# A change to a kernel

A Trainium2 kernel in Tile. Each change is traced through the code before it is run; then its result is given, and at the end why.

## The inputs

From the reference program:

~~~python
D_MODEL = 2048
BATCH = 1
SEQ = 512
DEPTH = 1
HG_HEADS = 8
HG_DK = 128
HG_DV = 128
HG_FDIM = HG_HEADS * HG_DK
HG_WIDTH = HG_HEADS * HG_DV
HG_CHUNK = 64
NSA_HEADS = 16
NSA_KV = 4
NSA_HG = NSA_HEADS // NSA_KV
HEAD_DIM = 128
NSA_WIDTH = NSA_HEADS * HEAD_DIM
NSA_KVW = NSA_KV * HEAD_DIM
CMP_LEN = 32
CMP_STRIDE = 16
CMP_HIDDEN = 512
SEL_LEN = 64
SEL_TOPK = 16
WINDOW = 512
Q_BLOCK = 128
ROPE_THETA = 500000.0
ROT_DIM = HEAD_DIM // 4
EPS = 1e-6
IN_SPLITS = (HG_FDIM, HG_FDIM, HG_WIDTH, HG_WIDTH,
             NSA_WIDTH,
             NSA_KVW, NSA_KVW, NSA_KVW, NSA_KVW, NSA_KVW, NSA_KVW,
             3 * NSA_HEADS, NSA_WIDTH,
             2 * D_MODEL)
IN_COLS = sum(IN_SPLITS)
kernel_name = "hgrn2_nsa_gated_hybrid"
_first_inputs = setup_inputs
_narrow_inputs = setup_inputs
~~~

The reference program's inputs, by name, type and shape:

~~~text
x: float32 [1, 512, 2048]
norm_w: float32 [1, 2048]
w_in: float32 [1, 2048, 15408]
hg_lb_logits: float32 [2, 1024]
hg_norm_w: float32 [1, 128]
cmp_k_pos: float32 [1, 32, 128]
cmp_k_w1: float32 [1, 4096, 512]
cmp_k_b1: float32 [1, 512]
cmp_k_w2: float32 [1, 512, 128]
cmp_v_pos: float32 [1, 32, 128]
cmp_v_w1: float32 [1, 4096, 512]
cmp_v_b1: float32 [1, 512]
cmp_v_w2: float32 [1, 512, 128]
w_branch_hg: float32 [1, 1024, 2048]
w_branch_nsa: float32 [1, 2048, 2048]
w_out: float32 [1, 2048, 2048]
final_norm_w: float32 [2048]
~~~

## The kernel

This version passes the check below. Parts that the changes do not touch are left out, as marked.

~~~python
from contextlib import ExitStack
import numpy as np
import concourse.bass as bass
import concourse.tile as tile
from concourse import mybir
F32 = mybir.dt.float32
F32R = mybir.dt.float32r
U8 = mybir.dt.uint8
AF = mybir.ActivationFunctionType
OP = mybir.AluOpType
AX = mybir.AxisListType
P = 128
S = 512
D = 2048
KD = D // P
NG = 26
HG = 8
GROUPS = 4
HPG = 4
DH = 128
CLEN = 32
CSTR = 16
NC = 31
CH = 512
ROT = 32
THETA = 500000.0
EPS = 1e-6
NEG = -1e30
SCALE = DH ** -0.5
C_HQ, C_HF, C_HI, C_HZ = 0, 1024, 2048, 3072
C_Q = 4096
C_KC, C_VC, C_KS, C_VS, C_KW, C_VW = 6144, 6656, 7168, 7680, 8192, 8704
C_G = 9216
C_Z = 9264
C_M = 11312
LEVELS = (2, 4, 8, 16)
R_LB, R_HGW, R_KB, R_VB, R_KP, R_VP, N_ROWS = 0, 16, 17, 21, 25, 57, 89
N_MASK = len(LEVELS) * 64 + 64 + 128
CF_ID, CF_CAUSAL, CF_CADD, CF_CMUL, CF_COS, CF_SIN, CF_N = 0, 128, 640, 768, 896, 1408, 1920
# ... lines 40 to 65 left out
def body(tc, a, out):
    nc = tc.nc
    w_in = a["w_in"]
    def pool(name, **kw):
        return tc.tile_pool(name=name, bufs=1, **kw)
# ... lines 71 to 73 left out
    wp = top.enter_context(pool("w"))
    pp = top.enter_context(pool("ps", space=bass.MemoryType.PSUM))
    PS = {"pj": 3, "sc": 2, "pt": 2, "po": 1}
    psum = lambda tag: pp.tile([P, S], F32, name=tag, bufs=PS[tag])
    bank = lambda: psum("pj")
    sbank = lambda: psum("sc")
    tbank = lambda: psum("pt")
    turn = {"n": 0}
    def lbank():
        turn["n"] += 1
        return psum(("sc", "pt")[turn["n"] % 2])
    ident = consts.tile([P, P], F32, name="ident")
    cm = consts.tile([P, N_MASK], U8, name="cm")
    sv = consts.tile([P, N_ROWS], F32, name="sv")
    lbt = consts.tile([P, HG], F32, name="lbt")
    omlb = consts.tile([P, HG], F32, name="omlb")
    nomlb = consts.tile([P, HG], F32, name="nomlb")
    ones = consts.tile([P, P], F32R, name="ones")
    epst = consts.tile([P, 1], F32, name="epst")
    ohg_d = dram.tile([HG, P, S], F32, name="ohg_d")
    ons_d = dram.tile([GROUPS * HPG, P, S], F32, name="ons_d")
    gat_d = dram.tile([2, KD, P, S], F32, name="gat_d")
    part_d = dram.tile([KD, P, S], F32, name="part_d")
    z_d = dram.tile([GROUPS * HPG, P, S], F32, name="z_d")
    def load_w(src, k0, nk, *cols, raw=None, hi=None, lo=None, urgent=True):
        wd = sum(n for _, n in cols)
        raw = raw or wp.tile([P, 1024], F32, name="wr", bufs=3)
        hi = hi or wp.tile([P, 1024], F32R, name="wh", bufs=2)
        lo = lo or wp.tile([P, 1024], F32R, name="wl", bufs=2)
        n = nk * wd
        v = lambda t: t[:, :n].rearrange("p (k c) -> p k c", k=nk)
        o = 0
        for c0, w in cols:
            nc.sync.dma_start(v(raw)[:, :, o:o + w],
                              src[k0 * P:(k0 + nk) * P, c0:c0 + w].rearrange("(k p) c -> p k c", p=P))
            o += w
        with tc.high_priority() if urgent else ExitStack():
            nc.scalar.copy(hi[:, :n], raw[:, :n])
            nc.vector.tensor_tensor(lo[:, :n], raw[:, :n], hi[:, :n].bitcast(F32), op=OP.subtract)
        return v(hi), v(lo)
    def split(hi, lo, src):
        nc.scalar.copy(hi, src)
        nc.vector.tensor_tensor(lo, src, hi.bitcast(F32), op=OP.subtract)
    def mm3(acc, lh, ll, rh, rl, start, stop, **kw):
        nc.tensor.matmul(acc, lhsT=lh, rhs=rh, start=start, stop=False, **kw)
        nc.tensor.matmul(acc, lhsT=lh, rhs=rl, start=False, stop=False, **kw)
        nc.tensor.matmul(acc, lhsT=ll, rhs=rh, start=False, stop=stop, **kw)
    def proj_units(acc, src, c0, ncol, xh, xl, nk):
        for k0 in range(0, nk, 8):
            wh, wl = load_w(src, k0, 8, (c0, ncol))
            for k in range(8):
                mm3(acc, wh[:, k], wl[:, k], xh[:, k0 + k], xl[:, k0 + k],
                    k0 + k == 0, k0 + k == nk - 1)
                yield
    def proj_v(vb, cols):
        for k0 in range(0, KD, 4):
            wh, wl = load_w(w_in, k0, 4, *cols)
            for k in range(4):
                for i in range(4):
                    kk = k0 + k
                    ts = slice(i * P, (i + 1) * P)
                    mm3(vb[i // 2][:, (i % 2) * 256:(i % 2) * 256 + 256], xh[:, kk, ts], xl[:, kk, ts],
                        wh[:, k], wl[:, k], kk == 0 and i % 2 == 0, kk == KD - 1, skip_group_check=True)
                    yield
    def merge_gates(n0, n1, pl, tag="mg"):
        for n in range(n0, n1):
            acc = bank()
            yield from proj_units(acc, w_in, C_M + n * P, P, xh, xl, KD)
            st = pl.tile([P, S], F32, name=tag, bufs=2)
            nc.scalar.activation(st, acc, AF.Sigmoid)
            nc.gpsimd.dma_start(gat_d[n // KD, n % KD], st)
    def z_units(n0, n1, pl, tag="mg"):
        for n in range(n0, n1):
            acc = bank()
            yield from proj_units(acc, w_in, C_Z + n * DH, DH, xh, xl, KD)
            st = pl.tile([P, S], F32, name=tag, bufs=2)
            nc.scalar.activation(st, acc, AF.Sigmoid)
            nc.vector.tensor_tensor(st, acc, st, op=OP.mult)
            nc.gpsimd.dma_start(z_d[n], st)
    def sevens(src, c_lo, c_hi, kh, side, chain, keeps, done):
        X, Y = chain
        s1, s2, s5 = keeps
        h = S // 2
        def block(r, c0):
            return src[r * kh * P:(r + 1) * kh * P, c0:c0 + P].rearrange("(k p) c -> p k c", p=P)
        v = lambda t: t[:, :kh * P].rearrange("p (k c) -> p k c", k=kh)
        def load(r, c0, dst=None):
            if dst is None:
                dst = wp.tile([P, 1024], F32, name="wr", bufs=3)
            nc.sync.dma_start(v(dst), block(r, c0))
            return dst
        def add(dst, r, c0):
            nc.gpsimd.dma_start(v(dst), block(r, c0), accum_op=OP.add)
        def parts(raw):
            hi, lo = (wp.tile([P, 1024], F32R, name=n, bufs=2) for n in ("wh", "wl"))
            with tc.high_priority():
                split(hi[:, :kh * P], lo[:, :kh * P], raw[:, :kh * P])
            return v(hi), v(lo)
        def product(acc, p, w, first):
            av = acc.rearrange("p (b t) -> p b t", b=2)
            for k in range(kh):
                x = side(p, k)
                nc.tensor.matmul(av, lhsT=w[0][:, k], rhs=x, start=first and k == 0, stop=False, skip_group_check=True)
                nc.tensor.matmul(av[:, 0], lhsT=w[1][:, k], rhs=x[:, 0], start=False, stop=k == kh - 1,
                                 skip_group_check=True)
                if k % 2:
                    yield
        load(0, c_lo, X)
        A = bank()
        w = parts(X)
        add(X, 0, c_hi)
        load(0, c_hi, Y)
        yield from product(A, 0, w, True)
        nc.scalar.copy(s1, A)
        B = bank()
        w = parts(X)
        add(Y, 1, c_hi)
        add(X, 1, c_hi)
        yield from product(B, 1, w, True)
        nc.scalar.copy(s5, B)
        b22 = load(1, c_hi)
        w, w2 = parts(X), parts(b22)
        add(X, 1, c_lo)
        yield from product(A, 2, w, False)
        nc.scalar.copy(s2, A)
        yield from product(B, 3, w2, False)
        nc.vector.tensor_tensor(s2, B, s2, op=OP.add)
        yield from product(A, 4, parts(Y), False)
        nc.vector.tensor_tensor(s5, A, s5, op=OP.add)
        b21 = load(1, c_lo)
        B = bank()
        yield from product(B, 5, parts(b21), True)
        nc.vector.tensor_tensor(s2[:, :h], s2[:, :h], s2[:, h:], op=OP.add)
        nc.vector.tensor_tensor(s2[:, h:], s5[:, :h], s5[:, h:], op=OP.add)
        nc.vector.tensor_tensor(s1, B, s1, op=OP.add)
        nc.vector.tensor_tensor(s1[:, :h], s1[:, :h], s1[:, h:], op=OP.add)
        yield from product(A, 6, parts(X), False)
        nc.scalar.copy(s5[:, :h], A[:, h:])
        nc.vector.tensor_tensor(s1[:, h:], A[:, :h], s5[:, :h], op=OP.add)
        done(s1, s2)
    def proj_t(*args):
        weave(proj_units(*args), 0)
    def weave(main, n_main, side=(), n_side=0):
        side = iter(side)
        done = 0
        for n, _ in enumerate(main):
            while done * n_main < n * n_side:
                next(side, None)
                done += 1
        for _ in side:
            pass
    xp = ExitStack()
    xpool = xp.enter_context(pool("x"))
    xhl = xpool.tile([P, 2, KD, S], F32R, name="xhl")
    xh, xl = xhl[:, 0], xhl[:, 1]
    gt = xpool.tile([P, 4, 48], F32, name="gt")
    hgp = ExitStack()
    vpool = hgp.enter_context(pool("hgv"))
    xtp = ExitStack()
    xtpool = xtp.enter_context(pool("xt"))
    xt = [xtpool.tile([P, D], F32, name="xt", bufs=4) for _ in range(4)]
    with pool("st_a") as sp:
        wu = []
        def load_x(i):
            for c in (0, D // 2):
                nc.sync.dma_start(xt[i][:, c:c + D // 2], a["x"][0, i * P:(i + 1) * P, c:c + D // 2])
        nwrow = xt[3][0:1, :]
        nc.sync.dma_start(nwrow, a["norm_w"])
        load_x(0)
        nc.scalar.dma_start(ident, a["cf"][:, CF_ID:CF_ID + P])
        nw = sp.tile([P, D], F32, name="nw")
        nc.gpsimd.partition_broadcast(nw, nwrow, channels=P)
        nc.vector.memset(epst, EPS)
        nc.vector.memset(ones.bitcast(F32), 1.0 / P)
        warm = sp.tile([P, 1], F32, name="warm")
        nc.scalar.activation(warm, epst, AF.Sqrt)
        ps = psum("po")
        for _ in range(23):
            nc.tensor.matmul(ps, lhsT=ones, rhs=ones[:, None, :].to_broadcast([P, 4, P]), start=True, stop=True)
        vt = vpool.tile([P, 4, 2, P], F32, name="vt", bufs=2)
        accs = []
        def load_first(k):
            wu.append(load_w(w_in, 4 * k, 4, (C_HI, 256), (C_G, 48), urgent=False,
                             raw=sp.tile([P, 4 * 304], F32, name="wraw", bufs=2),
                             hi=sp.tile([P, 4 * 304], F32R, name="wfh", bufs=4),
                             lo=sp.tile([P, 4 * 304], F32R, name="wfl", bufs=4)))
        def normalise(i):
            x = xt[i]
            ss = sp.tile([P, 2], F32, name="ss", bufs=4)
            h0, h1 = slice(0, D // 2), slice(D // 2, D)
            sq = sp.tile([P, D // 2], F32, name="sq", bufs=1)
            sq2 = sp.tile([P, D // 2], F32, name="sq2", bufs=1)
# ... lines 266 to 268 left out
            for k0 in (8, 12):
                c = slice(k0 * P, (k0 + 4) * P)
                nc.gpsimd.tensor_tensor(x[:, c], x[:, c], nw[:, c], op=OP.mult)
            nc.vector.tensor_tensor(ss[:, :1], ss[:, :1], ss[:, 1:], op=OP.add)
            nc.scalar.activation(ss[:, :1], ss[:, :1], AF.Sqrt, scale=1.0 / D, bias=epst)
            nc.vector.reciprocal(ss[:, :1], ss[:, :1])
            for k0 in range(0, KD, 4):
                c = slice(k0 * P, (k0 + 4) * P)
                if k0 < 8:
                    nc.vector.scalar_tensor_tensor(x[:, c], x[:, c], ss[:, :1], nw[:, c], op0=OP.mult, op1=OP.mult)
                else:
                    nc.vector.tensor_scalar(x[:, c], x[:, c], ss[:, :1], None, op0=OP.mult)
        def transposed(i, k0):
            ts = slice(i * P, (i + 1) * P)
            ps = lbank().rearrange("p (k t) -> p k t", k=4)
            for k in range(4):
                nc.tensor.transpose(ps[:, k], xt[i][:, (k0 + k) * P:(k0 + k + 1) * P], ident)
            split(xh[:, k0:k0 + 4, ts], xl[:, k0:k0 + 4, ts], ps)
        def first(i, k0):
            ts = slice(i * P, (i + 1) * P)
            wh, wl = wu[k0 // 4]
            for k in range(4):
                mm3(accs[i][:, :304], xh[:, k0 + k, ts], xl[:, k0 + k, ts], wh[:, k], wl[:, k],
                    k0 + k == 0, k0 + k == KD - 1)
        normalise(0)
        accs = [psum(t) for t in ("pj", "pj", "pj", "po")]
# ... lines 295 to 302 left out
        rows = sp.tile([N_ROWS, P], F32, name="rows")
        for r0, n, src in ((R_LB, 16, a["hg_lb_logits"].rearrange("o (r c) -> (o r) c", c=P)),
                           (R_HGW, 1, a["hg_norm_w"]),
                           (R_KB, 4, a["cmp_k_b1"].rearrange("o (r c) -> (o r) c", c=P)),
                           (R_VB, 4, a["cmp_v_b1"].rearrange("o (r c) -> (o r) c", c=P)),
                           (R_KP, CLEN, a["cmp_k_pos"][0]),
                           (R_VP, CLEN, a["cmp_v_pos"][0])):
            nc.sync.dma_start(rows[r0:r0 + n, :], src)
        cmf = sp.tile([P, N_MASK], F32, name="cmf")
        nc.sync.dma_start(cmf, a["cm"])
        for i in range(1, 4):
            normalise(i)
            for k0 in range(0, KD, 4):
                transposed(i, k0)
                first(i, k0)
        for i in range(4):
            nc.scalar.copy(vt[:, i].rearrange("p e c -> p (e c)"), accs[i][:, :256])
        for i in range(4):
            nc.scalar.activation(gt[:, i], accs[i][:, 256:304], AF.Sigmoid)
        nc.gpsimd.tensor_copy(cm, cmf)
        ps = lbank()
        nc.tensor.transpose(ps[:, :N_ROWS], rows, ident[:N_ROWS, :N_ROWS])
        nc.vector.tensor_copy(sv, ps[:, :N_ROWS])
        m = sp.tile([P, HG], F32, name="lm")
        e = sp.tile([P, 2, HG], F32, name="le")
# ... lines 328 to 331 left out
        nc.scalar.activation(e, e, AF.Exp)
        nc.vector.tensor_tensor(m, e[:, 0], e[:, 1], op=OP.add)
        nc.vector.reciprocal(m, m)
        nc.vector.tensor_tensor(lbt, e[:, 0], m, op=OP.mult)
        nc.vector.tensor_scalar(omlb, lbt, -1.0, 1.0, op0=OP.mult, op1=OP.add)
        nc.vector.tensor_scalar(nomlb, omlb, -1.0, None, op0=OP.mult)
    vts = {0: vt}
    def values(pr):
        vb = [bank() for _ in range(2)]
        yield from proj_v(vb, ((C_HI + pr * 256, 256),))
        v = vts[pr] = vpool.tile([P, 4, 2, P], F32, name="vt", bufs=2)
        for n in range(2):
            nc.scalar.copy(v[:, 2 * n:2 * n + 2].rearrange("p j e c -> p (j e c)"), vb[n])
    with pool("mg") as mp:
        sx = mp.tile([P, 2, 4, 8, 256], F32R, name="sx")
        H = D // 2
        def sums():
            for t in range(2):
                b = xt[2 + t]
                nc.vector.tensor_tensor(b[:, H:], b[:, H:], b[:, :H], op=OP.subtract)
            for t in range(2):
                b, u = xt[2 + t], xt[t]
                nc.vector.tensor_tensor(b[:, :H], u[:, :H], b[:, :H], op=OP.subtract)
            for t in range(2):
                b, u = xt[2 + t], xt[t]
                nc.vector.scalar_tensor_tensor(u[:, :H], u[:, :H], -1.0, b[:, H:], op0=OP.mult, op1=OP.subtract)
            for t in range(2):
                u = xt[t]
                nc.vector.scalar_tensor_tensor(u[:, H:], u[:, H:], -1.0, u[:, :H], op0=OP.mult, op1=OP.subtract)
            for n, (i0, c0) in enumerate(((2, H), (0, 0), (0, H), (2, 0))):
                for t in range(2):
                    for k0 in (0, 4):
                        ps = lbank().rearrange("p (k t) -> p k t", k=4)
                        for k in range(4):
                            c = c0 + (k0 + k) * P
                            nc.tensor.transpose(ps[:, k], xt[i0 + t][:, c:c + P], ident)
                        ts = slice(t * P, (t + 1) * P)
                        split(sx[:, 0, n, k0:k0 + 4, ts], sx[:, 1, n, k0:k0 + 4, ts], ps)
                        yield
        weave(values(1), 64, sums(), 16)
        def xside(p, k):
            if p in (1, 2, 3, 4):
                return sx[:, :, p - 1, k]
            k, t = {0: (k, 0), 5: (8 + k, 0), 6: (8 + k, 1)}[p]
            return xhl[:, :, k, t * 256:(t + 1) * 256]
        kept = xtpool.tile([P, 4, S], F32, name="xt", bufs=4)
        for n in range(0, NG, 2):
            w = xtpool.tile([P, 2, 1024], F32, name="xt", bufs=4)
            s2 = mp.tile([P, S], F32, name="s2", bufs=2)
            m = n // 2 % 2
            def gates(lo, hi):
                for o, v, sign in ((0, lo, 1.0), (1, hi, -1.0)):
                    nc.scalar.activation(v, v, AF.Sigmoid, scale=sign)
                    nc.gpsimd.dma_start(gat_d[(n + o) // KD, (n + o) % KD], v)
            for _ in sevens(w_in, C_M + n * P, C_M + (n + 1) * P, 8, xside, (w[:, 0], w[:, 1]),
                            (kept[:, m], s2, kept[:, 2 + m]), gates):
                pass
    xtp.close()
    with pool("hg") as hp:
        hgw = sv[:, R_HGW:R_HGW + 1]
        heads = {}
        odd = lambda v: v.rearrange("p j (n two) -> p j n two", two=2)[:, :, :, 1]
        tiles = lambda v: v.rearrange("p (j t) -> p j t", j=4)
        def hg_proj(head):
            pr, e = divmod(head, 2)
            if pr > 1 and not e:
                yield from values(pr)
            pq = bank()
            yield from proj_units(pq, w_in, C_HQ + head * P, P, xh, xl, KD)
            qf = hp.tile([P, 4, 192], F32, name="qf", bufs=2)
            nc.scalar.copy(qf[:, :, 0:P], tiles(pq))
            pz = bank()
            yield from proj_units(pz, w_in, C_HZ + head * P, P, xh, xl, KD)
            pf = bank()
            yield from proj_units(pf, w_in, C_HF + head * P, P, xh, xl, KD)
            sg = hp.tile([P, S], F32, name="sg", bufs=2)
            zs = hp.tile([P, S], F32, name="zs", bufs=2)
            nc.scalar.activation(zs, pz, AF.Sigmoid)
            nc.scalar.activation(sg, pf, AF.Sigmoid)
            nc.vector.tensor_tensor(zs, pz, zs, op=OP.mult)
            heads[head] = sg, qf, zs
        def hg_core(head):
            sg, qf, zs = heads[head]
            vt, e = vts[head // 2], head % 2
            q = qf[:, :, 0:P]
            kt = hp.tile([P, S], F32, name="kt", bufs=2)
            pre = hp.tile([P, S], F32, name="pre", bufs=2)
            suf = hp.tile([P, S], F32, name="suf", bufs=2)
            nc.vector.tensor_scalar(kt, sg, nomlb[:, head:head + 1], omlb[:, head:head + 1],
                                    op0=OP.mult, op1=OP.add)
            nc.vector.tensor_scalar(pre, sg, omlb[:, head:head + 1], lbt[:, head:head + 1],
# ... lines 423 to 425 left out
            ad = hp.tile([P, 4, P], F32, name="ad", bufs=2)
# ... lines 427 to 430 left out
            def grow(h):
                w = h // 2
                half = lambda v: v.rearrange("p (n two w) -> p n two w", two=2, w=w)
                pv, fv = half(pre), half(suf)
                whole = lambda v: v[:, :, w - 1:w].to_broadcast([P, S // h, w])
                nc.gpsimd.tensor_tensor(fv[:, :, 0], fv[:, :, 0], whole(pv[:, :, 1]), op=OP.mult)
                nc.vector.tensor_tensor(pv[:, :, 1], pv[:, :, 1], whole(pv[:, :, 0]), op=OP.mult)
            def decayed(h):
                grow(h)
                half = lambda v: v.rearrange("p (n two h) -> p n two h", two=2, h=h)
                up = lambda v: v.rearrange("p j (m two h) -> p j m two h", two=2, h=h)[:, :, :, 1]
                qk = hp.tile([P, S], F32, name="qk", bufs=3)
                nc.gpsimd.tensor_tensor(half(qk)[:, :, 0], half(kt)[:, :, 0], half(suf)[:, :, 0], op=OP.mult)
                nc.vector.tensor_tensor(up(tiles(qk)), up(q), up(tiles(pre)), op=OP.mult)
                return qk
# ... lines 446 to 485 left out
            kd = hp.tile([P, 3 * P], F32, name="kd", bufs=2)
            qd = hp.tile([P, 3, P], F32, name="qd", bufs=2)
# ... lines 488 to 498 left out
            kn = hp.tile([P, 3 * P], F32, name="kn", bufs=2)
# ... lines 500 to 503 left out
            st = hp.tile([P, 3, P], F32, name="st", bufs=2)
# ... lines 505 to 515 left out
            for j in range(4):
                c = slice(j * P, (j + 1) * P)
                nc.tensor.matmul(po[:, c], lhsT=vt[:, j, e], rhs=ad[:, j], start=True, stop=j == 0)
                if j:
                    nc.tensor.matmul(po[:, c], lhsT=st[:, j - 1], rhs=qd[:, j - 1], start=False, stop=True)
            ow = hp.tile([P, S], F32, name="ow", bufs=2)
            ob = hp.tile([P, S], F32, name="ob", bufs=2)
            nc.scalar.activation(ob, po, AF.Square)
            nc.scalar.copy(ow, po)
            sh = hp.tile([P, S], F32R, name="sh", bufs=1)
            sl = hp.tile([P, S], F32R, name="sl", bufs=1)
            split(sh, sl, ob)
            yield
            yield
            pm = lbank()
            nc.tensor.matmul(pm, lhsT=ones, rhs=sh, start=True, stop=False)
            nc.tensor.matmul(pm, lhsT=ones, rhs=sl, start=False, stop=True)
            nc.scalar.activation(ob, pm, AF.Sqrt, bias=epst)
            nc.vector.reciprocal(ob, ob)
            nc.vector.scalar_tensor_tensor(ow, ow, hgw, ob, op0=OP.mult, op1=OP.mult)
            nc.vector.tensor_tensor(ow, ow, zs, op=OP.mult)
            nc.gpsimd.dma_start(ohg_d[head], ow)
        weave(hg_proj(0), 0)
        for head in range(HG - 1):
            weave(hg_proj(head + 1), 112 if head in (3, 5) else 48, hg_core(head), 17)
        weave(z_units(0, 3, hp), 48, hg_core(HG - 1), 17)
    hgp.close()
    nsa = ExitStack()
    ap = nsa.enter_context(pool("nsa"))
    cf = ap.tile([P, CF_COS - CF_CAUSAL], F32, name="cf")
    rope = ap.tile([ROT, 2 * S], F32, name="rope")
# ... lines 547 to 549 left out
    kcz = [ap.tile([P, GROUPS, 224], F32R, name=n) for n in ("kczh", "kczl")]
    vc_d = dram.tile([124, DH], F32, name="vc_d")
    def roped(ap, acc, dst):
        sh = ap.tile([ROT, S], F32, name="rsh", bufs=1)
        nc.scalar.copy(dst, acc)
        nc.vector.stream_shuffle(sh, dst[:ROT], mask=list(range(16, 32)) + list(range(16)))
        nc.gpsimd.tensor_tensor(sh, sh, sin, op=OP.mult)
        nc.vector.tensor_tensor(dst[:ROT], dst[:ROT], cos, op=OP.mult)
        nc.vector.tensor_tensor(dst[:ROT], dst[:ROT], sh, op=OP.add)
    with pool("cp") as cp:
        raws = []
        for c0 in (C_KC, C_VC):
            raw = cp.tile([P, GROUPS, S], F32, name="craw", bufs=2)
            raws.append(raw)
            for g in range(GROUPS):
                acc = bank()
                proj_t(acc, w_in, c0 + g * DH, DH, xh, xl, KD)
                if c0 == C_KC:
                    roped(cp, acc, raw[:, g])
                else:
                    nc.scalar.copy(raw[:, g], acc)
        og = [cp.tile([P, HG, S], F32R, name=n) for n in ("ogh", "ogl")]
        for h in range(0, HG, 2):
            raw = wp.tile([P, 1024], F32, name="wr", bufs=3)
            nc.sync.dma_start(raw.rearrange("p (h s) -> p h s", h=2), ohg_d[h:h + 2].rearrange("h p s -> p h s"))
            f = lambda t: t[:, h:h + 2].rearrange("p h s -> p (h s)")
            split(f(og[0]), f(og[1]), raw)
        def y_hg():
            for c in range(KD):
                acc = bank()
                yield from proj_units(acc, a["w_branch_hg"], c * P, P, og[0], og[1], HG)
                g = cp.tile([P, S], F32, name="mg", bufs=2)
                nc.scalar.dma_start(g, gat_d[0, c])
                nc.vector.tensor_tensor(g, acc, g, op=OP.mult)
                nc.gpsimd.dma_start(part_d[c], g)
        def both():
            yield from z_units(3, 8, cp)
            yield from y_hg()
        fill = both()
        for b in range(2):
            nc.vector.memset(kcz[b].bitcast(F32), 0.0)
        for b, (w1, w2, pos0, b0) in enumerate(((a["cmp_k_w1"], a["cmp_k_w2"], R_KP, R_KB),
                                                (a["cmp_v_w1"], a["cmp_v_w2"], R_VP, R_VB))):
            w2t = cp.tile([P, 4, DH], F32, name="w2t")
            nc.scalar.dma_start(w2t, w2.rearrange("(n p) c -> p n c", p=P))
            view = raws[b].rearrange("p g (c b) -> p b g c", b=CSTR)
            acc = sbank()
            for l0 in range(0, CLEN, 8):
                fr = cp.tile([P, 8, GROUPS, NC], F32, name="fr", bufs=1)
                fh = cp.tile([P, 8, GROUPS * NC], F32R, name="fh", bufs=2)
                fl = cp.tile([P, 8, GROUPS * NC], F32R, name="fl", bufs=2)
                sh, b1 = divmod(l0, CSTR)
                nc.vector.tensor_tensor(fr, view[:, b1:b1 + 8, :, sh:sh + NC],
                                        sv[:, pos0 + l0:pos0 + l0 + 8, None, None].to_broadcast([P, 8, GROUPS, NC]),
                                        op=OP.add)
                split(fh.rearrange("p l c -> p (l c)"), fl.rearrange("p l c -> p (l c)"),
                      fr.rearrange("p l g c -> p (l g c)"))
                for l in range(0, 8, 2):
                    for _ in range(6 + l // 2 % 2):
                        next(fill, None)
                    wh, wl = load_w(w1, l0 + l, 2, (0, CH), hi=cp.tile([P, 1024], F32R, name="ch", bufs=2),
                                    lo=cp.tile([P, 1024], F32R, name="cl", bufs=2))
                    for n in range(2):
                        mm3(acc[:124], fh[:, l + n], fl[:, l + n], wh[:, n], wl[:, n],
                            l0 + l + n == 0, l0 + l + n == CLEN - 1)
            hs = cp.tile([124, CH], F32, name="hs")
            nc.scalar.copy(hs, acc[:124])
            ps = tbank()
            for n in range(4):
                nc.tensor.transpose(ps[:, n * 124:(n + 1) * 124], hs[:, n * P:(n + 1) * P], ident[:124, :124])
            ht = cp.tile([P, 4, 124], F32, name="ht")
            for n in range(4):
# ... lines 622 to 624 left out
            if b == 0:
                for n in range(4):
                    nc.tensor.matmul(ps[:, :124], lhsT=w2t[:, n], rhs=ht[:, n], start=n == 0, stop=n == 3)
                pv = ps[:, :124].rearrange("p (g c) -> p g c", g=GROUPS)
                split(kcz[0][:, :, 96:96 + NC], kcz[1][:, :, 96:96 + NC], pv)
            else:
                for n in range(4):
                    nc.tensor.matmul(ps[:124, :DH], lhsT=ht[:, n], rhs=w2t[:, n], start=n == 0, stop=n == 3)
                vs = cp.tile([124, DH], F32, name="vs")
                nc.scalar.copy(vs, ps[:124, :DH])
                nc.gpsimd.dma_start(vc_d, vs)
        for _ in fill:
            pass
    ap = nsa.enter_context(pool("at"))
# ... lines 639 to 641 left out
    def nsa_proj(g):
        vb = [bank() for _ in range(2)]
        yield from proj_v(vb, ((C_VS + g * DH, DH), (C_VW + g * DH, DH)))
        vh = ap.tile([P, 4, 2, DH], F32R, name="vh", bufs=2)
        vl = ap.tile([P, 4, 2, DH], F32R, name="vl", bufs=2)
        for n in range(2):
            f = lambda t: t[:, 2 * n:2 * n + 2].rearrange("p j e c -> p (j e c)")
            split(f(vh), f(vl), vb[n])
        q = []
        for h in range(HPG):
            acc = bank()
            yield from proj_units(acc, w_in, C_Q + (g * HPG + h) * DH, DH, xh, xl, KD)
            raw = ap.tile([P, S], F32, name="raw", bufs=2)
            roped(ap, acc, raw)
            qh = ap.tile([P, S], F32R, name="qh", bufs=4)
            ql = ap.tile([P, S], F32R, name="ql", bufs=4)
            split(qh, ql, raw)
            q.append((qh, ql))
        kh = ap.tile([P, 2, S], F32R, name="kh", bufs=1)
        kl = ap.tile([P, 2, S], F32R, name="kl", bufs=1)
        for b, c0 in enumerate((C_KS, C_KW)):
            acc = bank()
            yield from proj_units(acc, w_in, c0 + g * DH, DH, xh, xl, KD)
            raw = ap.tile([P, S], F32, name="raw", bufs=2)
            roped(ap, acc, raw)
            split(kh[:, b], kl[:, b], raw)
        groups[g] = vh, vl, q, kh, kl
    def nsa_core(g):
        vh, vl, q, kh, kl = groups[g]
        vcz = [ap.tile([P, HPG, DH], F32R, name=n) for n in ("vczh", "vczl")]
        raw = ap.tile([P, S], F32, name="raw", bufs=2)
# ... lines 673 to 680 left out
        cs = ap.tile([P, S], F32, name="pc", bufs=1)
# ... lines 682 to 689 left out
        pc = ap.tile([P, S], F32, name="pc", bufs=1)
        st = ap.tile([P, 16], F32, name="cst", bufs=2)
# ... lines 692 to 703 left out
        ph = ap.tile([P, S], F32R, name="pch", bufs=1)
        pl = ap.tile([P, S], F32R, name="pcl", bufs=1)
        def cmp_t():
            ps = tbank()
            for i in range(4):
                nc.tensor.transpose(ps[:, i * P:(i + 1) * P], pc[:, i * P:(i + 1) * P], ident)
            split(ph, pl, ps)
        yield
        p3h = ap.tile([P, 2, HPG, P], F32R, name="p3h")
        p3l = ap.tile([P, 2, HPG, P], F32R, name="p3l")
        o3 = ap.tile([P, HPG, P], F32, name="o3")
        for h in range(HPG):
            qh, ql = q[h]
            sc = {}
            for i in (3, 2, 1, 0):
                n = (i + 1) * P
                qs = slice(i * P, n)
                s = sc[i] = ap.tile([P, 2, n], F32, name=f"s{i}", bufs=1)
                mx = ap.tile([P, 2], F32, name="mx", bufs=4)
                sm = ap.tile([P, 2], F32, name="sm", bufs=4)
# ... lines 724 to 752 left out
            pend = None
            def pv_mm(parts, hi, lo, last):
                for n, (j, b) in enumerate(parts):
                    w = slice(n * (4 - j) * P, (n + 1) * (4 - j) * P)
                    mm3(po[:, j * P:], vh[:, j, b], vl[:, j, b], hi[:, w], lo[:, w], False, last)
            for parts in (((3, 0), (3, 1)), ((2, 0), (2, 1)), ((1, 0),), ((0, 0),), ((1, 1),), ((0, 1),)):
# ... lines 759 to 767 left out
                else:
                    hi = ap.tile([P, o], F32R, name=f"pth{o}", bufs=o // 256)
                    lo = ap.tile([P, o], F32R, name=f"ptl{o}", bufs=o // 256)
                    split(hi, lo, ps[:, :o])
                    if pend:
                        pv_mm(*pend, False)
                    pend = (parts, hi, lo)
                yield
            pv_mm(*pend, True)
            ow = ap.tile([P, 384], F32, name="ow", bufs=2)
            nc.vector.tensor_copy(ow, po[:, :384])
            nc.scalar.copy(o3[:, h], po[:, 384:])
            nc.gpsimd.dma_start(ons_d[g * HPG + h][:, :384], ow)
            yield
        ps = sbank()
        for b in range(2):
            f = lambda t: t[:, b].rearrange("p h q -> p (h q)")
            mm3(ps, vh[:, 3, b], vl[:, 3, b], f(p3h), f(p3l), b == 0, b == 1)
        f = lambda t: t.rearrange("p h q -> p (h q)")
        nc.vector.tensor_tensor(f(o3), ps, f(o3), op=OP.add)
        nc.gpsimd.dma_start(ons_d[g * HPG:(g + 1) * HPG, :, 384:].rearrange("h p q -> p h q"), o3)
        yield
    weave(nsa_proj(0), 0)
    for g in range(GROUPS - 1):
        weave(nsa_proj(g + 1), 156, nsa_core(g), 48)
    weave(z_units(8, 16, ap, "raw"), 112, nsa_core(GROUPS - 1), 48)
    nsa.close()
    with pool("br") as bp:
        on = [bp.tile([P, 16, S], F32R, name=n) for n in ("onh", "onl")]
        fill = merge_gates(NG, 32, bp)
        for _ in range(20):
            next(fill)
        for h in range(0, 16, 2):
            raw, zr = (bp.tile([P, 1024], F32, name=n, bufs=3) for n in ("raw", "zr"))
            for d, src in ((raw, ons_d), (zr, z_d)):
                nc.sync.dma_start(d.rearrange("p (h s) -> p h s", h=2), src[h:h + 2].rearrange("h p s -> p h s"))
            nc.vector.tensor_tensor(raw, raw, zr, op=OP.mult)
            f = lambda t: t[:, h:h + 2].rearrange("p h s -> p (h s)")
            split(f(on[0]), f(on[1]), raw)
            for _ in range(8):
                next(fill, None)
        for _ in fill:
            pass
        mhl = xpool.tile([P, 2, KD, S], F32R, name="xhl")
        mh, ml = mhl[:, 0], mhl[:, 1]
        for c in range(KD):
            gg = bp.tile([P, 2, S], F32, name="gg", bufs=2)
            nc.scalar.dma_start(gg[:, 0], gat_d[1, c])
            nc.scalar.dma_start(gg[:, 1], part_d[c])
            pn = bank()
            proj_t(pn, a["w_branch_nsa"], c * P, P, on[0], on[1], 16)
            nc.vector.tensor_tensor(gg[:, 0], pn, gg[:, 0], op=OP.mult)
            nc.vector.tensor_tensor(gg[:, 0], gg[:, 0], gg[:, 1], op=OP.add)
            split(mh[:, c], ml[:, c], gg[:, 0])
    with pool("f") as fp:
        ht = fp.tile([P, 4, D], F32, name="hf")
        fw = fp.tile([P, D], F32, name="fw")
# ... lines 825 to 827 left out
        sums = fp.tile([P, 4, 5], F32, name="sums")
        rst = fp.tile([P, 4], F32, name="rst")
        def done(i, n, acc, c0=0, w=S, part=None):
            c = slice(n * S + c0, n * S + c0 + w)
            part = n if part is None else part
            nc.vector.tensor_tensor(ht[:, i, c], acc, ht[:, i, c], op=OP.add)
            sq = fp.tile([P, S], F32, name="sqf", bufs=2)
            nc.scalar.activation(sq[:, :w], ht[:, i, c], AF.Square, accum_out=sums[:, i, part:part + 1])
            if n < 3:
                nc.vector.tensor_tensor(ht[:, i, c], ht[:, i, c], fw[:, c], op=OP.mult)
        FINAL = (("pj", "pj", "pj", "po"), ("sc", "sc", "pt", "pt"))
# ... lines 839 to 849 left out
        whl = lambda n: fp.tile([P, 1024], F32R, name=n, bufs=8)
# ... lines 851 to 874 left out
_INS = ["x", "norm_w", "w_in", "hg_lb_logits", "hg_norm_w", "cmp_k_pos", "cmp_k_w1", "cmp_k_b1", "cmp_k_w2",
        "cmp_v_pos", "cmp_v_w1", "cmp_v_b1", "cmp_v_w2", "w_branch_hg", "w_branch_nsa", "w_out", "final_norm_w"]
def build(inputs):
# ... lines 878 to 883 left out
    for name, v in data.items():
        arrays[f"in_{name}_dram"] = v
        args[name] = nc.dram_tensor(f"in_{name}_dram", v.shape, mybir.dt.from_np(v.dtype),
# ... lines 887 to 889 left out
    out = nc.dram_tensor("out_0_dram", (1, S, D), F32, kind="ExternalOutput").ap()
# ... lines 891 to 893 left out
def kernel(**inputs):
    from concourse.bass_utils import run_bass_kernel_spmd as _run
    nc, arrays = build(inputs)
    r = _run(nc, [arrays], core_ids=[0])
    return r.results[0]["out_0_dram"]
~~~

## The check

Each version is built for the chip and then run in the instruction-level simulator with its race detector on. The run must end, and the outputs must be finite and agree with the reference within bounds. A version can fail by a data race, a semaphore race, a deadlock, NaN or inf, wrong values, a read of memory that it has not written, or a refusal by the build. The simulator fills memory that was never written with NaN and refuses most reads of bytes that still belong to an earlier tile. Tile gives a tile its slot at its first write; tiles of one tag take their slots in the order in which the code first writes them, while other ready work may be reordered; a deadlock over slots is found when the kernel is built.

## Change 1, to the kernel above

~~~diff
--- before.py
+++ after.py
@@ -13,7 +13,7 @@
 S = 512
 D = 2048
 KD = D // P
-NG = 26
+NG = 24
 HG = 8
 GROUPS = 4
 HPG = 4
@@ -98,8 +98,9 @@
     def load_w(src, k0, nk, *cols, raw=None, hi=None, lo=None, urgent=True):
         wd = sum(n for _, n in cols)
         raw = raw or wp.tile([P, 1024], F32, name="wr", bufs=3)
-        hi = hi or wp.tile([P, 1024], F32R, name="wh", bufs=2)
-        lo = lo or wp.tile([P, 1024], F32R, name="wl", bufs=2)
+        if hi is None:
+            hl = wp.tile([P, 2, 1024], F32R, name="whl", bufs=2)
+            hi, lo = hl[:, 0], hl[:, 1]
         n = nk * wd
         v = lambda t: t[:, :n].rearrange("p (k c) -> p k c", k=nk)
         o = 0
@@ -150,66 +151,79 @@
             nc.scalar.activation(st, acc, AF.Sigmoid)
             nc.vector.tensor_tensor(st, acc, st, op=OP.mult)
             nc.gpsimd.dma_start(z_d[n], st)
-    def sevens(src, c_lo, c_hi, kh, side, chain, keeps, done):
-        X, Y = chain
+    def sevens(src, c0, cw, kh, side, raws, parts, keeps, accs, done, nat=False):
         s1, s2, s5 = keeps
         h = S // 2
-        def block(r, c0):
-            return src[r * kh * P:(r + 1) * kh * P, c0:c0 + P].rearrange("(k p) c -> p k c", p=P)
-        v = lambda t: t[:, :kh * P].rearrange("p (k c) -> p k c", k=kh)
-        def load(r, c0, dst=None):
-            if dst is None:
-                dst = wp.tile([P, 1024], F32, name="wr", bufs=3)
-            nc.sync.dma_start(v(dst), block(r, c0))
-            return dst
-        def add(dst, r, c0):
-            nc.gpsimd.dma_start(v(dst), block(r, c0), accum_op=OP.add)
-        def parts(raw):
-            hi, lo = (wp.tile([P, 1024], F32R, name=n, bufs=2) for n in ("wh", "wl"))
+        nk = 1024 // cw
+        def load(r, j):
+            dst = raws().rearrange("p (k b c) -> p k b c", b=2, c=cw)
+            k0 = (r * kh + j * nk) * P
+            nc.sync.dma_start(dst.rearrange("p k b c -> p k (b c)"),
+                              src[k0:k0 + nk * P, c0:c0 + 2 * cw].rearrange("(k p) c -> p k c", p=P))
+            return dst[:, :, 0], dst[:, :, 1]
+        def add(dst, more):
             with tc.high_priority():
-                split(hi[:, :kh * P], lo[:, :kh * P], raw[:, :kh * P])
-            return v(hi), v(lo)
-        def product(acc, p, w, first):
-            av = acc.rearrange("p (b t) -> p b t", b=2)
-            for k in range(kh):
-                x = side(p, k)
-                nc.tensor.matmul(av, lhsT=w[0][:, k], rhs=x, start=first and k == 0, stop=False, skip_group_check=True)
-                nc.tensor.matmul(av[:, 0], lhsT=w[1][:, k], rhs=x[:, 0], start=False, stop=k == kh - 1,
-                                 skip_group_check=True)
-                if k % 2:
+                nc.vector.tensor_tensor(dst, dst, more, op=OP.add)
+        def product(acc, p, j, raw, first, last=True):
+            hl = parts().rearrange("p b (k c) -> p b k c", c=cw)
+            with tc.high_priority():
+                split(hl[:, 0], hl[:, 1], raw)
+            for k in range(nk):
+                x = side(p, j * nk + k)
+                start, stop = first and j + k == 0, last and j + k == kh - 1
+                for t, a_ in enumerate(acc):
+                    av = a_.rearrange("p (b t) -> p b t", b=2)
+                    ts = slice(t * P, (t + 1) * P)
+                    l0, l1, r = (x[:, 0, ts], x[:, 1, ts], hl[:, :, k]) if nat else (hl[:, 0, k], hl[:, 1, k], x)
+                    nc.tensor.matmul(av, lhsT=l0, rhs=r, start=start, stop=False, skip_group_check=True)
+                    nc.tensor.matmul(av[:, 0], lhsT=l1, rhs=r[:, 0], start=False, stop=stop, skip_group_check=True)
+                if nat or k % 2:
                     yield
-        load(0, c_lo, X)
-        A = bank()
-        w = parts(X)
-        add(X, 0, c_hi)
-        load(0, c_hi, Y)
-        yield from product(A, 0, w, True)
-        nc.scalar.copy(s1, A)
-        B = bank()
-        w = parts(X)
-        add(Y, 1, c_hi)
-        add(X, 1, c_hi)
-        yield from product(B, 1, w, True)
-        nc.scalar.copy(s5, B)
-        b22 = load(1, c_hi)
-        w, w2 = parts(X), parts(b22)
-        add(X, 1, c_lo)
-        yield from product(A, 2, w, False)
-        nc.scalar.copy(s2, A)
-        yield from product(B, 3, w2, False)
-        nc.vector.tensor_tensor(s2, B, s2, op=OP.add)
-        yield from product(A, 4, parts(Y), False)
-        nc.vector.tensor_tensor(s5, A, s5, op=OP.add)
-        b21 = load(1, c_lo)
-        B = bank()
-        yield from product(B, 5, parts(b21), True)
-        nc.vector.tensor_tensor(s2[:, :h], s2[:, :h], s2[:, h:], op=OP.add)
-        nc.vector.tensor_tensor(s2[:, h:], s5[:, :h], s5[:, h:], op=OP.add)
-        nc.vector.tensor_tensor(s1, B, s1, op=OP.add)
-        nc.vector.tensor_tensor(s1[:, :h], s1[:, :h], s1[:, h:], op=OP.add)
-        yield from product(A, 6, parts(X), False)
-        nc.scalar.copy(s5[:, :h], A[:, h:])
-        nc.vector.tensor_tensor(s1[:, h:], A[:, :h], s5[:, :h], op=OP.add)
+        def keep(s, acc):
+            for d, v in zip(s, acc):
+                nc.scalar.copy(d, v)
+        def total(s, acc):
+            for d, v in zip(s, acc):
+                nc.vector.tensor_tensor(d, v, d, op=OP.add)
+        def fold(dst, b, src):
+            for d, v in zip(dst, src):
+                nc.vector.tensor_tensor(d[:, b * h:(b + 1) * h], v[:, :h], v[:, h:], op=OP.add)
+        J = range(kh // nk)
+        U = [load(0, j) for j in J]
+        A = accs()
+        for j in J:
+            yield from product(A, 0, j, U[j][0], True)
+        keep(s1, A)
+        B = accs()
+        for j in J:
+            add(*U[j])
+            yield from product(B, 1, j, U[j][0], True)
+        keep(s5, B)
+        W = [load(1, j) for j in J]
+        for j in J:
+            add(U[j][0], W[j][1])
+            add(U[j][1], W[j][1])
+            yield from product(A, 2, j, U[j][0], False)
+        keep(s2, A)
+        for j in J:
+            yield from product(B, 3, j, W[j][1], False)
+        total(s2, B)
+        for j in J:
+            yield from product(A, 4, j, U[j][1], False)
+        total(s5, A)
+        B = accs()
+        for j in J:
+            add(U[j][0], W[j][0])
+            yield from product(B, 5, j, W[j][0], True)
+        fold(s2, 0, s2)
+        fold(s2, 1, s5)
+        total(s1, B)
+        fold(s1, 0, s1)
+        for j in J:
+            yield from product(A, 6, j, U[j][0], False)
+        for d, v, e in zip(s5, A, s1):
+            nc.scalar.copy(d[:, :h], v[:, h:])
+            nc.vector.tensor_tensor(e[:, h:], v[:, :h], d[:, :h], op=OP.add)
         done(s1, s2)
     def proj_t(*args):
         weave(proj_units(*args), 0)
@@ -227,8 +241,6 @@
     xhl = xpool.tile([P, 2, KD, S], F32R, name="xhl")
     xh, xl = xhl[:, 0], xhl[:, 1]
     gt = xpool.tile([P, 4, 48], F32, name="gt")
-    hgp = ExitStack()
-    vpool = hgp.enter_context(pool("hgv"))
     xtp = ExitStack()
     xtpool = xtp.enter_context(pool("xt"))
     xt = [xtpool.tile([P, D], F32, name="xt", bufs=4) for _ in range(4)]
@@ -250,7 +262,7 @@
         ps = psum("po")
         for _ in range(23):
             nc.tensor.matmul(ps, lhsT=ones, rhs=ones[:, None, :].to_broadcast([P, 4, P]), start=True, stop=True)
-        vt = vpool.tile([P, 4, 2, P], F32, name="vt", bufs=2)
+        vt = xpool.tile([P, 4, 2, P], F32, name="vt0")
         accs = []
         def load_first(k):
             wu.append(load_w(w_in, 4 * k, 4, (C_HI, 256), (C_G, 48), urgent=False,
@@ -336,12 +348,6 @@
         nc.vector.tensor_scalar(omlb, lbt, -1.0, 1.0, op0=OP.mult, op1=OP.add)
         nc.vector.tensor_scalar(nomlb, omlb, -1.0, None, op0=OP.mult)
     vts = {0: vt}
-    def values(pr):
-        vb = [bank() for _ in range(2)]
-        yield from proj_v(vb, ((C_HI + pr * 256, 256),))
-        v = vts[pr] = vpool.tile([P, 4, 2, P], F32, name="vt", bufs=2)
-        for n in range(2):
-            nc.scalar.copy(v[:, 2 * n:2 * n + 2].rearrange("p j e c -> p (j e c)"), vb[n])
     with pool("mg") as mp:
         sx = mp.tile([P, 2, 4, 8, 256], F32R, name="sx")
         H = D // 2
@@ -368,33 +374,49 @@
                         ts = slice(t * P, (t + 1) * P)
                         split(sx[:, 0, n, k0:k0 + 4, ts], sx[:, 1, n, k0:k0 + 4, ts], ps)
                         yield
-        weave(values(1), 64, sums(), 16)
+        weave(z_units(0, 3, mp, "s5"), 48, sums(), 16)
         def xside(p, k):
             if p in (1, 2, 3, 4):
                 return sx[:, :, p - 1, k]
             k, t = {0: (k, 0), 5: (8 + k, 0), 6: (8 + k, 1)}[p]
             return xhl[:, :, k, t * 256:(t + 1) * 256]
-        kept = xtpool.tile([P, 4, S], F32, name="xt", bufs=4)
+        raws = lambda: xtpool.tile([P, D], F32, name="xt", bufs=4)
+        n_part = [0]
+        def parts():
+            n_part[0] += 1
+            if n_part[0] % 3:
+                return wp.tile([P, 2, 1024], F32R, name="whl", bufs=2)
+            return mp.tile([P, 2, 1024], F32R, name="eh")
+        fill = z_units(3, 5, mp, "s5")
         for n in range(0, NG, 2):
-            w = xtpool.tile([P, 2, 1024], F32, name="xt", bufs=4)
-            s2 = mp.tile([P, S], F32, name="s2", bufs=2)
-            m = n // 2 % 2
+            two = wp.tile([P, 2, S], F32, name="wr", bufs=3)
+            keeps = [two[:, 0]], [two[:, 1]], [mp.tile([P, S], F32, name="s5", bufs=2)]
             def gates(lo, hi):
-                for o, v, sign in ((0, lo, 1.0), (1, hi, -1.0)):
+                for o, v, sign in ((0, lo[0], 1.0), (1, hi[0], -1.0)):
                     nc.scalar.activation(v, v, AF.Sigmoid, scale=sign)
                     nc.gpsimd.dma_start(gat_d[(n + o) // KD, (n + o) % KD], v)
-            for _ in sevens(w_in, C_M + n * P, C_M + (n + 1) * P, 8, xside, (w[:, 0], w[:, 1]),
-                            (kept[:, m], s2, kept[:, 2 + m]), gates):
+            for _ in sevens(w_in, C_M + n * P, P, 8, xside, raws, parts, keeps, lambda: [lbank()], gates):
                 pass
+            if n in (8, 16):
+                for _ in range(16):
+                    next(fill)
     xtp.close()
+    hgp = ExitStack()
+    vpool = hgp.enter_context(pool("hgv"))
     with pool("hg") as hp:
         hgw = sv[:, R_HGW:R_HGW + 1]
         heads = {}
+        def values(pr):
+            vb = [bank() for _ in range(2)]
+            yield from proj_v(vb, ((C_HI + pr * 256, 256),))
+            v = vts[pr] = vpool.tile([P, 4, 2, P], F32, name="vt", bufs=2)
+            for n in range(2):
+                nc.scalar.copy(v[:, 2 * n:2 * n + 2].rearrange("p j e c -> p (j e c)"), vb[n])
         odd = lambda v: v.rearrange("p j (n two) -> p j n two", two=2)[:, :, :, 1]
         tiles = lambda v: v.rearrange("p (j t) -> p j t", j=4)
         def hg_proj(head):
             pr, e = divmod(head, 2)
-            if pr > 1 and not e:
+            if pr and not e:
                 yield from values(pr)
             pq = bank()
             yield from proj_units(pq, w_in, C_HQ + head * P, P, xh, xl, KD)
@@ -537,8 +559,8 @@
             nc.gpsimd.dma_start(ohg_d[head], ow)
         weave(hg_proj(0), 0)
         for head in range(HG - 1):
-            weave(hg_proj(head + 1), 112 if head in (3, 5) else 48, hg_core(head), 17)
-        weave(z_units(0, 3, hp), 48, hg_core(HG - 1), 17)
+            weave(hg_proj(head + 1), 112 if head % 2 else 48, hg_core(head), 17)
+        weave(z_units(5, 8, hp), 48, hg_core(HG - 1), 17)
     hgp.close()
     nsa = ExitStack()
     ap = nsa.enter_context(pool("nsa"))
@@ -583,7 +605,7 @@
                 nc.vector.tensor_tensor(g, acc, g, op=OP.mult)
                 nc.gpsimd.dma_start(part_d[c], g)
         def both():
-            yield from z_units(3, 8, cp)
+            yield from z_units(8, 10, cp)
             yield from y_hg()
         fill = both()
         for b in range(2):
@@ -605,14 +627,14 @@
                 split(fh.rearrange("p l c -> p (l c)"), fl.rearrange("p l c -> p (l c)"),
                       fr.rearrange("p l g c -> p (l g c)"))
                 for l in range(0, 8, 2):
-                    for _ in range(6 + l // 2 % 2):
+                    for _ in range(5):
                         next(fill, None)
                     wh, wl = load_w(w1, l0 + l, 2, (0, CH), hi=cp.tile([P, 1024], F32R, name="ch", bufs=2),
                                     lo=cp.tile([P, 1024], F32R, name="cl", bufs=2))
                     for n in range(2):
                         mm3(acc[:124], fh[:, l + n], fl[:, l + n], wh[:, n], wl[:, n],
                             l0 + l + n == 0, l0 + l + n == CLEN - 1)
-            hs = cp.tile([124, CH], F32, name="hs")
+            hs = cp.tile([124, CH], F32, name="rsh", bufs=1)
             nc.scalar.copy(hs, acc[:124])
             ps = tbank()
             for n in range(4):
@@ -790,11 +812,14 @@
     weave(nsa_proj(0), 0)
     for g in range(GROUPS - 1):
         weave(nsa_proj(g + 1), 156, nsa_core(g), 48)
-    weave(z_units(8, 16, ap, "raw"), 112, nsa_core(GROUPS - 1), 48)
+    def last():
+        yield from z_units(10, 16, ap, "raw")
+        yield from merge_gates(NG, NG + 2, ap, "raw")
+    weave(last(), 112, nsa_core(GROUPS - 1), 48)
     nsa.close()
     with pool("br") as bp:
         on = [bp.tile([P, 16, S], F32R, name=n) for n in ("onh", "onl")]
-        fill = merge_gates(NG, 32, bp)
+        fill = merge_gates(NG + 2, 32, bp)
         for _ in range(20):
             next(fill)
         for h in range(0, 16, 2):
~~~

### Trace

1. The diff, in order.
 - `NG` 26 → 24.
 - `load_w`: one tile `whl` [P,2,1024], 2 slots in `wp`, replaces `wh`/`wl`.
 - `sevens`: rewritten. Raw tiles come from `xt`, DVE adds replace accumulating DMAs, parts come from `whl`/`eh`, banks from `lbank()`.
 - `hgv` opens later; the first `vt` becomes `vt0` in `xpool`.
 - `values` moves into `hg`; pair 1 is computed there.
 - In `mg`: `weave(z_units(0, 3, mp, "s5"), ...)`, a new generator `fill = z_units(3, 5, mp, "s5")`, tags `s5` and `eh`, and `two` in tag `wr`.
 - z units are re-split: 5–7 in `hg`, 8–9 in `cp`, 10–15 in `at`; merge gates 24–25 move to `at`, 26–31 stay in `br`.
 - `hs` takes tag `rsh`; the fill count in `cp` becomes 5.

2. `load_w`. Printed callers that pass `hi` also pass `lo` (`load_first`, the `ch`/`cl` caller), so skipping `lo` is harmless. `hl[:, 0]` is [P,1024]; `t[:, :n]` stays within it. 2 × 8 KiB equals the old 4 × 4 KiB. The call sites between lines 851 and 874 are left out.

3. `sevens` weights. With cw=128, `nk` = 8 and kh=8, so `J` is one trip. `load(0)` brings 256 adjacent columns: b11 and b12, as [P,8,2,128], 8 KiB, exactly one `xt` slot. Products: p0 b11; p1 b11+b12; p2 b11+b12+b22; p3 b22; p4 b12+b22; p5 b21; p6 all four. The old chain gave X and Y the same values at the same products. DVE adds run on fp32 SBUF operands, which is legal.

4. `sevens` sums. `keep(s1)` holds p0, `keep(s5)` p1, s2 = p0+p2 then + p1+p3, s5 = p1 + p0+p2+p4, and s1 = p0+p5. The folds and the final `d[:, :h]`, `e[:, h:]` lines match the old ones. `gates` now receives lists and indexes `lo[0]`, `hi[0]`. Values agree.

5. Do the banks accumulate rightly? For p0, `start` is true only at k=0 over all 512 columns; the second matmul adds into `av[:, 0]`. p2, p4, p6 pass `first` False, so they add onto A. The Trainium skill's PSUM page says a matmul without `first_mm` adds where the bit is set, and reads by ScalarE or VectorE do not change bits. A is in its own bank, so no other group's start clears it.

6. Bank slots. Three `lbank()` calls per trip alternate tags: one trip takes sc, pt, sc; the next pt, sc, pt, or the reverse. At most two live tiles share a tag, against 2 slots. The next trip's middle bank waits on a previous A or B, whose readers come earlier in the code. No cycle is seen.

7. Tag slots in `mg`. `xt` has 4 slots; each trip takes two, the first ones after `sums` has transposed the x tiles, whose reads precede. `whl` 2 and `eh` 1 are consumed in turn. `two` shares `wr` with `load_w`; its last readers are the `gates` activations and DMAs of the same trip. These close by code order.

8. Space in `mg`, in bytes: printed constants 1984, `wp` 28672, `xpool` 65536+768+4096, `xt` 32768, `mg` 65536+4096+8192. The sum is 211648 against about 208 KiB, leaving about 1,200. The `cp` phase: printed constants, `wp` and `xpool` 101056; `nsa` 3072+4096+7168 = 14336; `cp` 16384+2048+32768+4096+2048+3968+15872+16384+1984+512 = 96064. Total 211456, which fits only because `hs` shares `rsh`. Some tile declarations of `consts` and `at` may lie in left-out lines, so those totals are not final.

9. `hs` in `rsh`: [124,512] and [32,512] both need 2048 bytes per partition. All `roped(cp, ...)` calls precede the first `hs`, so the single slot is free in order.

10. `fill` in `mg`: are units 3 and 4 finished? `proj_units` with nk=16 runs k0 = 0 and 8 with 8 yields each: 16 yields per unit. The writes to `st` and `nc.gpsimd.dma_start(z_d[n], st)` stand after `yield from proj_units`, so they run only on the next resumption.
 - n=0 to 6: no resumption.
 - n=8: sixteen `next(fill)` reach the 16th yield, after unit 3's k=15. Its Sigmoid and store have not been emitted.
 - n=16: the first `next` emits unit 3's tail and stores `z_d[3]`, then starts unit 4 at k=0. The sixteenth stops after unit 4's k=15.
 - n=18, 20, 22: no resumption.
 That is 32 resumptions for 32 yields; unit 4's tail needs a 33rd.

11. Is there a 33rd? After the loop the lines are `xtp.close()`, `hgp = ExitStack()`. There is no `for _ in fill: pass`, unlike `cp` and `br`. Later `fill = both()` rebinds the name and drops the generator. So unit 4's Sigmoid, multiply and DMA are never built.

12. Does another line write `z_d[4]`? The z ranges are (0,3), (3,5), (5,8), (8,10), (10,16). Only (3,5) covers 4. The ranges run through `weave` are exhausted by its `for`; (8,10) is exhausted by the `next(fill, None)` calls in `cp`. `z_d` is a DRAM tile written only by `z_units` in the printed code.

13. Who reads it? In `br`, h=4 loads `z_d[4:6]` into `zr`, then `raw` is multiplied by `zr` and split into `on`, which feeds `w_branch_nsa` for every output column. The half for head 4 was never written, so the simulator has NaN there. No schedule changes this, since the store is absent.

14. Remaining places. Gates: `sevens` 0–23, `last` 24–25, `br` 26–31, all covered. `last` has 8 × 16 = 128 yields against `n_main` 112, so the side is merely consumed sooner. `pr and not e` gives pairs 1–3 at heads 2, 4, 6, whose preceding heads are odd, matching 112. `vt0` lives in `xpool` through `hg`.

15. The one fault that is certain on every schedule is the missing store of `z_d[4]`. It is first met when `br` loads h=4: a read of memory never written. Space is tight but the printed totals fit. The forecast is a failure by an unwritten read, with NaN as the nearest alternative label.

Verdict before the run: it reads memory that it has not written, or goes out of bounds (chance of passing: 3 in 100).

### Result

The version produced NaN or inf.

~~~text
NonfiniteError: z_d_78 has 65536 nan elements, 50%
~~~

## Trying a fix

Steps 10 to 13 found this fault. The message's `z_d_78` is `z_d`: its 65536 NaNs are P × S = 128 × 512, one head, and 50% of the pair `z_d[4:6]`. This repair drains `fill` while `mp` is open, after the loop, before `xtp.close()`.

~~~diff
--- before.py
+++ after.py
@@ -401,4 +401,6 @@
                 for _ in range(16):
                     next(fill)
+        for _ in fill:
+            pass
     xtp.close()
     hgp = ExitStack()
~~~

The 33rd resumption emits the Sigmoid, the multiply and the store of `z_d[4]`, and ends the generator. Its `st` takes one of the two `s5` slots, so no space is added, and its `pj` bank has already received its products. Ranges (0,3), (3,5), (5,8), (8,10), (10,16) then cover all heads. The main risk is a second fault that NaN hid, such as wrong values in the final output. Chance of passing: 93 in 100.

The patched version passed the check.

The pass confirms that the missing store of `z_d[4]` was the only fault this check finds; the patched version was not run on a chip. The patch cures the fault and gives up no part of the change. Unit 4's tail is emitted after the last trip, so its `pj` bank stays held through the trips n = 18 to 22. The printed code shows no other undrained generator.

## Why change 1 failed

The deciding rule comes from the code: statements after a generator's last yield need one more resumption. Before the change every `z_units` generator ran to its end, through `weave` or through the `next(fill, None)` calls of `cp`, so each store was emitted.

By the code a chip would multiply head 4 by stale DRAM bytes, so it would be harmed too; not run.

The trace in hindsight. Steps 10 to 13 decided the case and hold. One qualification: step 15 forecast a failure by an unwritten read, with NaN as "the nearest alternative label"; the checker reported the missing write under that second label.

The pass of the patched version settles the doubts on space, bank slots and sums for this check, since its patch only adds the drain of `fill`. Step 8 had left its totals open over omitted lines, and step 2 named call sites that it could not see. The trace named no second fault, and the run showed none.

To carry over. When a generator that emits work after its last yield is advanced by a fixed count of `next`, count one resumption more than its yields, or check that a later loop drains it while the pool of its tiles is still open and its name is not yet rebound.
